# A change to a kernel

A Trainium2 kernel in raw Bass. Each change is traced through the code before it is run; then its result is given, and at the end why.

## The inputs

From the reference program:

~~~python
D_MODEL = 1024
BATCH = 1
SEQ = 1024
DEPTH = 1
GRID_W = 64
CTX_LEN = 256
HGRN_HEADS = 4
HGRN_KEY = 128
HGRN_VAL = 128
HGRN_KDIM = HGRN_HEADS * HGRN_KEY
HGRN_WIDTH = HGRN_HEADS * HGRN_VAL
CONV_WIDTH = D_MODEL - HGRN_WIDTH
CONV_KERNEL = 31
CONV_PAD = CONV_KERNEL // 2
CHUNK = 64
D_FF = (((8 * D_MODEL + 2) // 3 + 255) // 256) * 256
N_MOD = 6
EPS = 1e-6
F_MIN = 1e-30
PROJ_SIZES = (HGRN_KDIM, HGRN_KDIM, HGRN_KDIM, HGRN_WIDTH, HGRN_WIDTH, CONV_WIDTH, CONV_WIDTH)
D_IN = sum(PROJ_SIZES)
kernel_name = "hybrid_hgrn2_conformer_dit_block"
_drawn_inputs = setup_inputs
def setup_inputs(seed: int = 0) -> dict:
    key = jax.random.key(seed)
    ks = jax.random.split(key, 24)
    f32 = jnp.float32
    nrm = lambda k, shape, s: jax.random.normal(k, shape, f32) * s
    gain = lambda k, shape: 1.0 + 0.05 * jax.random.normal(k, shape, f32)
    return {
        "x": nrm(ks[0], (BATCH, SEQ, D_MODEL), 1.0),
        "c": nrm(ks[1], (BATCH, D_MODEL), 1.0),
        "ctx": nrm(ks[2], (BATCH, CTX_LEN, D_MODEL), 1.0),
        "c_ctx": nrm(ks[3], (D_MODEL,), 1.0),
        "w_mod": nrm(ks[4], (DEPTH, D_MODEL, N_MOD * D_MODEL), 0.5 * D_MODEL ** -0.5),
        "b_mod": nrm(ks[5], (DEPTH, N_MOD * D_MODEL), 0.02),
        "pre_mix_g": gain(ks[6], (DEPTH, D_MODEL)),
        "post_mix_g": gain(ks[7], (DEPTH, D_MODEL)),
        "pre_ffn_g": gain(ks[8], (DEPTH, D_MODEL)),
        "post_ffn_g": gain(ks[9], (DEPTH, D_MODEL)),
        "w_in": nrm(ks[10], (DEPTH, D_MODEL, D_IN), D_MODEL ** -0.5),
        "w_out": nrm(ks[11], (DEPTH, D_MODEL, D_MODEL), D_MODEL ** -0.5),
        "hgrn_lb_fwd": nrm(ks[12], (DEPTH, HGRN_KDIM), 1.0),
        "hgrn_lb_bwd": nrm(ks[13], (DEPTH, HGRN_KDIM), 1.0),
        "hgrn_onorm_g": gain(ks[14], (DEPTH, HGRN_VAL)),
        "conv_dw_w": nrm(ks[15], (DEPTH, CONV_KERNEL, CONV_WIDTH), CONV_KERNEL ** -0.5),
        "conv_dw_b": nrm(ks[16], (DEPTH, CONV_WIDTH), 0.02),
        "conv_ln_g": gain(ks[17], (DEPTH, CONV_WIDTH)),
        "conv_ln_b": nrm(ks[18], (DEPTH, CONV_WIDTH), 0.02),
        "ffn_w_gate": nrm(ks[19], (DEPTH, D_MODEL, D_FF), D_MODEL ** -0.5),
        "ffn_w_up": nrm(ks[20], (DEPTH, D_MODEL, D_FF), D_MODEL ** -0.5),
        "ffn_w_down": nrm(ks[21], (DEPTH, D_FF, D_MODEL), D_FF ** -0.5),
    }
def setup_inputs(seed=0):
    import zlib
    import numpy as np
    out = dict(_drawn_inputs(seed))
    spreads = {}
    factors = {'ctx': 8.0,
     'c_ctx': 8.0,
     'post_mix_g': 3.716,
     'pre_ffn_g': 2.999,
     'post_ffn_g': 3.787,
     'hgrn_onorm_g': 5.134,
     'conv_dw_b': 7.192,
     'conv_ln_g': 4.607,
     'conv_ln_b': 21.7}
    for name, (base, spread) in spreads.items():
        noise = np.random.default_rng([zlib.crc32(name.encode()), seed]).standard_normal(out[name].shape)
        drawn = base * np.exp(spread * noise) if base else spread * noise
        out[name] = __import__('jax').numpy.asarray(drawn.astype(out[name].dtype))
    for name, factor in factors.items():
        out[name] = (out[name] * factor).astype(out[name].dtype)
    return out
~~~

## The kernel

This version passes the check below. Parts that the changes do not touch are left out, as marked.

~~~python
from contextlib import ExitStack
import numpy as np
import concourse.bass as bass
from concourse import mybir
F32 = mybir.dt.float32
F32R = mybir.dt.float32r
U8 = mybir.dt.uint8
ALU = mybir.AluOpType
ACT = mybir.ActivationFunctionType
P = 128
DM = 1024
KT = DM // P
SEQ = 1024
CTX = 256
TOK = CTX + SEQ
XT, CT = SEQ // P, CTX // P
NT = XT + CT
HEADS = 4
GRID = 64
ROWS = SEQ // GRID
TAPS = 31
PAD = TAPS // 2
DFF = 2816
FT = DFF // P
EPS = 1e-6
F_MIN = 1e-30
# ... lines 27 to 32 stand in the diff
TILES = [("b", 3072), ("a", 2560), ("ff", 512), ("fb", 1024), ("q", 0), ("g", 2048), ("v", 1536)]
# ... lines 34 to 39 stand in the diff
GRING = 3
GEMM_BY = ["dve" if k in ("g", "a") else "act" for _, k, _ in UNITS]
SCAN = 3
USES = [("level", l, hf) for l in range(LEVELS + 1) for hf in range(2)]
_scan = [[("turn", g, d) for d in range(2)] for g in range(SCAN)], [[("outer", g, d) for d in range(2)] for g in range(SCAN)]
# ... lines 45 to 51 left out
LRING, LBASE = 5, 3
# ... lines 53 to 60 left out
TURN_AT, OUTER_AT = 8, 9
OUT_AT = 12
PE_STEPS = [[] for _ in UNITS]
for _i, _u in enumerate(USES):
# ... lines 65 to 75 stand in the diff
TAIL = [("sum", 0), ("sum", 1), ("part", 4, 0), ("part", 4, 1), ("part", 5, 0), ("var",), ("part", 5, 1),
        ("rb", 0), ("rb", 1), ("part", 6, 0), ("part", 6, 1), ("part", 7, 0), ("part", 7, 1)]
TAIL += [("full", t, n) for t in range(4) for n in range(2)] + [("gate", 0), ("gate", 1)]
TAIL_BY = ["dve" if u[0] in ("sum", "rb") else "act" for u in TAIL]
TAIL_AT = [0, 0, 2, 2, 3, 3, 4, 4, 4, 5, 5, 6, 6, 7, 7, 8, 8, 9, 10, 10, 11, 12, 12]
TRING = 3
LAST_EARLY = TAIL.index(("full", 3, 1))
def taps_after(after, u):
    return range(sum(after[:u]), sum(after[:u + 1]))
N_GACT, N_GDVE = GEMM_BY.count("act"), GEMM_BY.count("dve")
# ... lines 86 to 88 left out
BODY_STEPS = 41
# ... lines 90 to 95 left out
    return max(u for u, (q, kind, _) in enumerate(UNITS) if q == p and kind != "vt")
def kernel_program(nc, x, ctx, w_mod, w_in, w_out, ffn_w_gate, ffn_w_up, ffn_w_down,
                   conv_dw_w, vectors, ident_in, masks_in, out):
    with ExitStack() as es:
        free = [(nc.sbuf_base + 31) // 32 * 32]
        spot = {}
        def sb(name, shape, dt=F32, offset=None):
            if offset is None:
                offset = free[0]
                free[0] += (int(np.prod(shape[1:])) * (1 if dt == U8 else 4) + 31) // 32 * 32
            spot[name] = offset
            return nc.alloc_sbuf_tensor_at(name, shape, dt, offset=offset)
        RAW = 3
# ... lines 109 to 113 left out
        RAW0 = free[0]
# ... lines 115 to 118 left out
        ident = sb("ident", [P, P])
        masks = sb("masks", [P, LEVELS, P], U8)
        vec = sb("vec", [P, NVEC])
        taps = sb("taps", [P, 4, TAPS])
        mod = sb("mod", [P, 6, KT, 2])
        gain = sb("gain", [P, KT, 2])
        gain2 = sb("gain2", [P, KT])
        gate = sb("gate", [P, 2, KT])
        silc = sb("silc", [P, KT, 32])
# ... lines 128 to 131 left out
        ones = sb("ones", [P, P])
        eps = sb("eps", [P, 1])
        ss = sb("ss", [P, 2, NT])
        rr = sb("rr", [P, 2, NT])
# ... lines 136 to 138 left out
        hT = sb("hT", [P, 2, KT, TOK], F32R)
        A0 = spot["hT"]
        cat = sb("cat", [P, 8, SEQ])
        W0 = free[0]
        F = sb("F", [P, 2, TOK])
        K = sb("K", [P, 2, TOK])
# ... lines 145 to 147 left out
        V = sb("V", [P, NT, P])
        AT = sb("AT", [P, SEQ])
        S = sb("S", [P, 2, XT, P])
        KC = sb("KC", [P, SEQ], offset=spot["S"])
        KTok = sb("KTok", [P, 2, 3, P])
        free[0] += 1024
# ... lines 154 to 168 stand in the diff
        sig_t = sb("sigt", [P, 8, DM], offset=A0)
        WO_AT = {0: A0 + 32768, 1: A0 + 40960, 2: A0 + 49152, 3: A0 + 49152, 4: A0 + 57344, 5: A0 + 65536,
                 6: A0 + 73728, 7: RAW0 + 20480}
        wo_t = [sb(f"wo{k}", [P, 2, DM], F32R, offset=WO_AT[k]) for k in range(KT)]
        wo_in = [sb(f"woin{k}", [P, 2, DM], offset=WO_AT[k]) for k in range(KT)]
        PART_AT = [spot["conv_u"]] + [RAW0 + 4096 * i for i in range(5)] + [W0, W0 + 4096]
        part = [sb(f"part{t}", [P, DM], offset=PART_AT[t]) for t in range(XT)]
# ... lines 176 to 194 left out
        def h2_block(t, q):
            sl = slice((t % 4) * P, (t % 4 + 1) * P)
# ... lines 197 to 211 left out
        bank = [es.enter_context(nc.psum_tensor(f"bank{i}", [P, BANK], F32)) for i in range(8)]
        x1_dram = nc.dram_tensor("x1_scratch", [SEQ, DM], F32, kind="Internal").ap()
        def sem(name):
            return es.enter_context(nc.semaphore(name))
        small_in = sem("small_in")
        x_in = [sem(f"x_in{i}") for i in range(NT)]
        mod_in = [sem(f"mod_in{i}") for i in range(KT)]
        raw_in = [sem(f"raw_in{i}") for i in range(RAW)]
        x1_in = [sem(f"x1_in{i}") for i in range(3)]
        x1_store = [sem(f"x1_store{i}") for i in range(3)]
        res_in = [sem(f"res_in{i}") for i in range(XT)]
        slot_in = [sem(f"slot_in{i}") for i in range(6)]
        wo_sem = [sem(f"wo_in{i}") for i in range(KT)]
        out_done = [sem(f"out_done{i}") for i in range(XT)]
        pe_cols, cols_done, sil_sig, lb_exp = sem("pe_cols"), sem("cols_done"), sem("sil_sig"), sem("lb_exp")
# ... lines 227 to 234 stand in the diff
        k_ready, kc_ready, q_ready = sem("k_ready"), sem("kc_ready"), sem("q_ready")
        state_done, sq_ready, rs_ready, conv_done = sem("state_done"), sem("sq_ready"), sem("rs_ready"), sem("conv_done")
        tail_full, tail_act, tail_dve = sem("tail_full"), sem("tail_act"), sem("tail_dve")
        ln_centred, ln_square, ln_sum = sem("ln_centred"), sem("ln_square"), sem("ln_sum")
        ln_root, ln_rstd, ln_normed, ln_sig, ln_out = (sem("ln_root"), sem("ln_rstd"), sem("ln_normed"),
                                                       sem("ln_sig"), sem("ln_out"))
        cat_hi, cat_lo, o_hi, o_lo = sem("cat_hi"), sem("cat_lo"), sem("o_hi"), sem("o_lo")
        last_hi, last_lo, mix_sum = sem("last_hi"), sem("last_lo"), sem("mix_sum")
        g_full, g_done = sem("g_full"), sem("g_done")
        mix_full, mix_root, mix_done, x1_root = sem("mix_full"), sem("mix_root"), sem("mix_done"), sem("x1_root")
        h2_used = sem("h2_used")
        x2_ready, h2_full, h2_free, h2_hi, h2_lo = (sem("x2_ready"), sem("h2_full"), sem("h2_free"),
# ... lines 247 to 265 left out
        def first(s):
            return isinstance(s, int) and s == 0
        def cat_tile(i):
            return cat[:, bass.ds(i, 1), :].rearrange("p o n -> p (o n)")
        def tap_views(h, n):
            k = n + (n >= PAD)
            t0, t1 = max(0, PAD - k), GRID - max(0, k - PAD)
            out = cat_tile(h + 4).rearrange("p (r c) -> p r c", c=GRID)[:, :, t0:t1]
            src = conv_u[:].rearrange("p (r c) -> p r c", c=GRID)[:, :, t0 + k - PAD:t1 + k - PAD]
# ... lines 275 to 281 left out
        wm = w_mod.rearrange("l (k p) (m n) -> (l m) k p n", p=P, m=6)
        win = w_in.rearrange("l (k p) n -> (l p) k n", p=P)
        wo = w_out.rearrange("l (k p) n -> (l k) p n", p=P)
        wg = ffn_w_gate.rearrange("l (k p) n -> (l p) k n", p=P)
        wu = ffn_w_up.rearrange("l (k p) n -> (l p) k n", p=P)
        wd = ffn_w_down.rearrange("l (k p) n -> (l k) p n", p=P)
        MODS = [1, 0, 2, 3, 4, 5]
        CHUNK_AT = [1, 2, 3, 5, 6, 7]
        NCH = len(CHUNK_AT)
        SLOT = [0, 1, 2, 0, 1, 2, 1]
        SLOT_TILES = [[p for p in range(NTILE) if SLOT[p] == r] for r in range(RAW)]
        def head_fill(s, p):
            mine = SLOT_TILES[SLOT[p]]
            return s * len(mine) + (mine.index(p) + 1)
        def ffn_rounds(eng, body):
            body(0, 0)
            body(1, 1)
            with eng.Fori(0, (NGROUP - 3) // 2) as r:
                body(r * 2 + 2, 0)
                body(r * 2 + 3, 1)
            body(NGROUP - 1, (NGROUP - 1) % 2)
        def gu_no(n, j):
            return j if first(n) else n * 6 + (j - 2)
        def down_no(n, j):
# ... lines 306 to 311 stand in the diff
            sp.dma_start(vrow[0:NVEC, :], vectors).then_inc(small_in, 16)
            sp.dma_start(trow[0:TAPS, :], conv_dw_w.rearrange("l t n -> (l t) n")).then_inc(small_in, 16)
            sp.dma_start(ident[:], ident_in).then_inc(small_in, 16)
            sp.dma_start(mask32[:], masks_in).then_inc(small_in, 16)
            def load_x(t):
                n = TORD[t]
                sp.dma_start(xst[:, t, :], cf[n] if n < CT else xf[n - CT]).then_inc(x_in[t], 16)
            def load_mod(n):
                for k in range(KT):
                    if n:
                        sp.wait_ge(mod_full, (n - 1) * KT + k + 1)
                    sp.dma_start(mraw[:, k, :], wm[MODS[n], k]).then_inc(mod_in[k], 16)
            def load_chunk(c):
                if c < NCH:
                    sp.wait_ge(mod_full, 2 * KT)
                else:
                    sp.wait_ge(mod_used, c - NCH + 1)
                sp.dma_start(mraw[:, CHUNK_AT[c % NCH], :], wm[MODS[2 + c // KT], c % KT]).then_inc(chunk_in[c % NCH], 16)
            def load_tile(s, p):
                col = (s - 1) * P + (P + TILES[p][1])
                mine = SLOT_TILES[SLOT[p]]
                k = mine.index(p)
                if k:
                    sp.wait_ge(gemm_full, s * NUNIT + (last_unit(mine[k - 1]) + 1))
                elif not first(s):
# ... lines 337 to 358 stand in the diff
            def load_ffn(i, n, kind):
                row = n * 2 + int(kind[1])
                at = row if kind[0] == "d" else row * P
                at = at if isinstance(at, int) else sp.snap(at)
                if kind[0] == "d":
                    sp.dma_start(slot_raw[i][:, 1, :].rearrange("p (o n) -> p o n", o=1),
                                 wd[bass.ds(at, 1)].rearrange("o p n -> p o n")).then_inc(slot_in[i], 16)
                else:
                    w = wg if kind[0] == "g" else wu
                    sp.dma_start(slot_raw[i][:, 1, :].rearrange("p (k n) -> p k n", k=KT),
                                 w[:, :, bass.ds(at, P)]).then_inc(slot_in[i], 16)
# ... lines 370 to 417 left out
        def _(pe):
            def mm(o, l, r, start, stop):
                return pe.matmul(o, l, r, start=start, stop=stop, skip_group_check=True)
# ... lines 421 to 430 left out
            def mod_step(n, k):
                b0, bt = LBASE + 2 * n, 7
                if k < KT:
                    pe.wait_ge(mod_in[k], 16 * (n + 1))
                    for q in range(2):
                        g = 32 * (2 * (k % 2) + q)
                        ins = mm(bank[b0][g:g + 32, :], silc[:, k, :], mraw[:, k, q * BANK:(q + 1) * BANK],
                                 k < 2, k >= KT - 2)
                    ins.then_inc(mod_full, 1)
                else:
                    pe.wait_ge(mod_row, n + 1)
                    if n:
                        pe.wait_ge(mod_done, n)
                    for j in range(KT):
# ... lines 445 to 470 stand in the diff
                pe.wait_ge(act_sem if who == "act" else dve_sem, s * n + ((1 - ago) * n + k + 1))
            def project(s, u):
                p, kind, n = UNITS[u]
                b = bank[u % GRING]
                if n == 0 and kind != "vt":
                    pe.wait_ge(w_lo, s * NTILE + (p + 1))
                wait_bank(GEMM_BY, GRING, u, s, gemm_act, gemm_dve)
                def w(k):
                    return [ring[SLOT[p]][:, q, k * P:(k + 1) * P] for q in range(2)]
                if kind == "vt":
                    v = UNITS.index((p, "v", n))
                    pe.wait_ge(gemm_act, s * N_GACT + (N_GACT + ordinal(GEMM_BY, v) + 1))
                    for t in range(min(4, NT - 4 * n)):
                        ins = pe.transpose(b[:, t * P:(t + 1) * P], vT[:, n % 2, t * P:(t + 1) * P], ident[:])
                else:
# ... lines 486 to 491 stand in the diff
            def use(h, i):
                kind, a1, a2 = USES[i]
                b = bank[LBASE + i % LRING]
                wait_bank(USE_BY, LRING, i, h, use_act, use_dve)
# ... lines 496 to 527 left out
                elif kind == "o":
# ... lines 529 to 532 left out
                    for cc in range(4):
                        ch = a1 * 4 + cc
                        o = b[:, cc * P:(cc + 1) * P]
                        sl = slice(ch * P, (ch + 1) * P)
# ... lines 537 to 539 left out
                elif kind == "ssq":
                    pe.wait_ge(sq_ready, h * 2 + 2)
                    for ch in range(XT):
                        ins = mm(b[:, ch:ch + 1], AT[:, ch * P:(ch + 1) * P], ones[:, 0:1], True, True)
                else:
                    if a1 == 0:
                        pe.wait_ge(rs_ready, h + 1)
                    for cc in range(4):
# ... lines 548 to 573 stand in the diff
                u = TAIL[i]
                b = bank[i % TRING]
                if i >= TRING:
                    who = TAIL_BY[i - TRING]
                    pe.wait_ge(tail_act if who == "act" else tail_dve, ordinal(TAIL_BY, i - TRING) + 1)
                if u[0] == "sum":
                    if u[1] == 0:
                        pe.wait_ge(conv_done, HEADS)
# ... lines 582 to 713 left out
        def _(act):
# ... lines 715 to 721 left out
            def x_rms(t):
                act.wait_ge(x_in[t], 16)
                if step.n:
                    step.wait()
                step(act.activation(junk[:], xst[:, t, :], ACT.Square, accum_out=ss[:, 0, t:t + 1]))
                step.wait()
                act.activation(ss[:, 1, t:t + 1], ss[:, 0, t:t + 1], ACT.Sqrt, bias=eps[:], scale=1.0 / DM).then_inc(x_root, 1)
            def mod_rows(n):
                act.wait_ge(mod_full, KT * (n + 1))
                act.activation(mrow[:, n % 2, :], bank[LBASE + 2 * n][:], ACT.Copy).then_inc(mod_row, 1)
            act.sem_inc(gemm_act, N_GACT)
            act.sem_inc(use_act, N_UACT)
# ... lines 734 to 749 stand in the diff
                    return
                act.wait_ge(gemm_full, s * NUNIT + (u + 1))
                b = bank[u % GRING]
                sl = slice(n * BANK, (n + 1) * BANK)
                if kind in ("ff", "fb"):
# ... lines 755 to 757 left out
                    act.activation(F[:, 0 if kind == "ff" else 1, n * BANK:n * BANK + w], b[:, 0:w],
                                   ACT.Sigmoid).then_inc(gemm_act, 1)
                elif kind == "q":
                    act.activation(qraw[:, sl], b[:], ACT.Copy, scale=float(P) ** -0.5).then_inc(gemm_act, 1)
# ... lines 762 to 800 left out
            def act_body(s, gemm, rec, more):
                for u in range(NUNIT):
                    p, _, n = UNITS[u]
# ... lines 804 to 808 left out
                    if u == last_unit(NTILE - 2) + 2 and more:
                        head_hi(s + 1, 0)
                    if n == 0 and 1 <= p < NTILE - 1 and p != NTILE - 2:
                        head_hi(s, p + 1)
                    if rec:
                        for i in PE_STEPS[u]:
                            act_use(s - 1, i)
# ... lines 816 to 824 stand in the diff
                act.wait_ge(wo_sem[k], 16)
                act.activation(wo_t[k][:, 0], wo_in[k][:, 1], ACT.Copy).then_inc(o_hi, 1)
            def cat_parts(k, hf=None):
                sl = slice(0, SEQ) if hf is None else slice(hf * BANK, (hf + 1) * BANK)
                act.activation(cat_hi_t[:, k, sl], cat[:, k, sl], ACT.Copy).then_inc(cat_hi if k != 3 else last_hi, 1)
            def squares(hf):
                for j in range(4):
                    sl = slice(hf * BANK, (hf + 1) * BANK)
                    act.wait_ge(ln_centred, 4 * hf + j + 1)
                    act.activation(sig_t[:, 4 + j, sl], cat[:, 4 + j, sl], ACT.Square).then_inc(ln_square, 1)
            def ln_roots():
                i = TAIL.index(("var",))
                act.wait_ge(tail_full, i + 1)
                act.activation(lss[:, 0, :], bank[i % TRING][:, 0:XT], ACT.Sqrt, bias=eps[:],
                               scale=1.0 / BANK).then_inc(tail_act, 1)
            def swish_sig(hf):
                for j in range(4):
                    sl = slice(hf * BANK, (hf + 1) * BANK)
# ... lines 843 to 913 left out
            def mix_root_(t):
# ... lines 915 to 917 left out
                act.activation(rr[:, 1, t:t + 1], ss[:, 1, t:t + 1], ACT.Sqrt, bias=eps[:],
                               scale=1.0 / DM).then_inc(mix_root, 1)
            def x1_root_(t):
# ... lines 921 to 923 left out
                act.activation(rr[:, 0, t:t + 1], ss[:, 0, t:t + 1], ACT.Sqrt, bias=eps[:],
                               scale=1.0 / DM).then_inc(x1_root, 1)
            def h2_part(t):
# ... lines 927 to 929 left out
                for k in range(4, KT):
                    step(act.activation(h2f[:, k, :], bank[7][:, (k - 4) * P:(k - 3) * P], ACT.Identity,
                                        scale=gain2[:, k:k + 1], bias=mod[:, 3, k, 0:1]))
# ... lines 933 to 943 left out
            def act_pair(n, pair, par):
# ... lines 945 to 950 left out
                for p in range(2):
                    pos = 2 * pair + p
                    fi, hf, _ = gu_at(n, pos)
# ... lines 954 to 983 left out
            for t in range(XT):
# ... lines 985 to 988 left out
                act.activation(rr[:, 0, t:t + 1], ss[:, 0, t:t + 1], ACT.Sqrt, bias=eps[:],
                               scale=1.0 / DM).then_inc(y_root, 1)
        @block.gpsimd
        def _(pool):
            def lo_part(lo, full, hi):
                return pool.tensor_tensor(lo, full, hi.bitcast(F32), ALU.subtract)
# ... lines 995 to 1006 stand in the diff
                for p in range(NTILE):
                    head_lo(s, p)
            def wo_lo(i):
                k = WO_ORDER[i]
                pool.wait_ge(o_hi, i + 1)
                lo_part(wo_t[k][:, 1], wo_in[k][:, 1], wo_t[k][:, 0]).then_inc(o_lo, 1)
            def cat_low(i):
                k, hf = (i, None) if i < len(EARLY) else CAT_ORDER[i - len(EARLY)]
                sl = slice(0, SEQ) if hf is None else slice(hf * BANK, (hf + 1) * BANK)
                pool.wait_ge(cat_hi, i + 1)
                lo_part(cat_lo_t[:, k, sl], cat[:, k, sl], cat_hi_t[:, k, sl]).then_inc(cat_lo, 1)
# ... lines 1018 to 1045 left out
        def _(dve):
# ... lines 1047 to 1063 left out
            dve.tensor_tensor(silc[:, :, 0:2].rearrange("p k a -> p a k"), silt[:],
                              vec[:, 0:2 * KT].rearrange("p (a k) -> p a k", a=2), ALU.mult).then_inc(cols_done, 1)
# ... lines 1066 to 1070 left out
            step(dve.tensor_tensor(lb[:, 0, :], lbt[:, 0, :], lbt[:, 0, :], ALU.subtract))
            step.wait()
            step(dve.tensor_scalar(lb[:, 1, :], lb[:, 0, :], -1.0, 1.0, ALU.mult, ALU.add))
            step(dve.tensor_scalar(lb[:, 2, :], lb[:, 0, :], 1.0, -1.0, ALU.mult, ALU.add))
            def norm_x(t):
# ... lines 1076 to 1082 stand in the diff
                if n < 2:
                    c0 = n * 2 * KT
# ... lines 1085 to 1102 stand in the diff
                src, w, acc = mraw[:, CHUNK_AT[c % NCH], :], silc[:, k, 0:1], macc[:, n, :]
                if k == 0:
                    ins = dve.tensor_scalar(acc, src, w, None, ALU.mult)
                else:
# ... lines 1107 to 1131 stand in the diff
                sl = slice(n * BANK, (n + 1) * BANK)
                if kind == "g":
                    dve.wait_ge(g_sig, s * 2 + (n + 1))
                    dve.tensor_tensor(cat_tile(s)[:, sl], b[:], cat_tile(s)[:, sl], ALU.mult).then_inc(gemm_dve, 1)
                elif kind == "a":
                    dve.wait_ge(gemm_full, s * NUNIT + (u + 1))
                    dve.wait_ge(gemm_act, s * N_GACT + (N_GACT + n + 1))
                    c = cat_tile(s + 4)[:, sl]
                    dve.tensor_tensor(conv_u[:, sl], b[:], c, ALU.mult).then_inc(gemm_dve, 1)
            def conv_start(h):
                dve.wait_ge(gemm_dve, h * N_GDVE + N_GDVE + 2)
                c = cat_tile(h + 4)
                bias = vec[:, bass.ds(h + R_DWB, 1)]
                conv_last[0] = step(dve.tensor_scalar(c, conv_u[:], tap_weight(h, PAD), bias, ALU.mult, ALU.add))
            def conv_tap(h, n):
                out, src, w = tap_views(h, n)
# ... lines 1148 to 1169 left out
            def rec_level(h, l, part):
                bs = 1 << (l - 1)
                half = TOK // 2
# ... lines 1173 to 1207 left out
            def rec_states(h, g):
                for d in range(2):
                    i = USES.index(("outer", g, d))
                    dve.wait_ge(use_full, h * NUSE + (i + 1))
                    for j in range(3):
                        n = 3 * g + j
                        src = bank[LBASE + i % LRING][:, j * P:(j + 1) * P]
# ... lines 1215 to 1249 left out
            def rec_step(h, u, part):
# ... lines 1251 to 1255 left out
                elif level:
                    rec_level(h, level, part)
                elif part == 0:
                    pass
                elif OUTER_AT <= u < OUTER_AT + SCAN:
# ... lines 1261 to 1267 stand in the diff
                        rec_step(s - 1, u, 0)
                    if UNITS[u][1:] == ("a", 1):
                        conv_start(s)
                    for n in taps_after(taps, u):
# ... lines 1272 to 1290 stand in the diff
                for j in range(4):
                    c = cat[:, 4 + j, hf * BANK:(hf + 1) * BANK]
                    ins = dve.scalar_tensor_tensor(c, bank[i % TRING][:], -1.0 / BANK, c, ALU.mult, ALU.add)
                    ins.then_inc(ln_centred, 1)
                dve.wait_ge(ln_centred, 4 * hf + 4)
                dve.sem_inc(tail_dve, 1)
            def sum_squares():
# ... lines 1298 to 1300 left out
                dve.tensor_tensor(sig_t[:, 4], sig_t[:, 4], sig_t[:, 5], ALU.add).then_inc(ln_sum, 1)
# ... lines 1302 to 1304 left out
            def normed(hf):
                i = TAIL.index(("rb", hf))
                dve.wait_ge(tail_full, i + 1)
                for j in range(4):
                    c = cat[:, 4 + j, hf * BANK:(hf + 1) * BANK]
                    dve.tensor_tensor(c, bank[i % TRING][:], c, ALU.mult).then_inc(ln_normed, 1)
                dve.wait_ge(ln_normed, 4 * hf + 4)
                dve.sem_inc(tail_dve, 1)
            def swish(hf):
                for j in range(4):
                    sl = slice(hf * BANK, (hf + 1) * BANK)
                    dve.wait_ge(ln_sig, 4 * hf + j + 1)
                    dve.tensor_tensor(cat[:, 4 + j, sl], cat[:, 4 + j, sl], sig_t[:, 4 + j, sl], ALU.mult).then_inc(ln_out, 1)
# ... lines 1318 to 1324 stand in the diff
                    sum_squares()
                elif u == 3:
                    rstds()
                elif u == 4 or u == 5:
                    normed(u - 4)
                elif u == 6 or u == 7:
                    swish(u - 6)
            for hf in range(2):
                sl = slice(hf * BANK, (hf + 1) * BANK)
# ... lines 1334 to 1336 left out
            def mix_add(t):
                if t == 0:
                    dve.wait_ge(tail_act, TAIL_BY.count("act"))
                for n in range(2):
                    sl = slice(n * BANK, (n + 1) * BANK)
# ... lines 1342 to 1378 left out
            def dve_pair(n, pair, par):
# ... lines 1380 to 1390 left out
                for p in range(2):
                    pos = 2 * pair + p
                    fi, hf, _ = gu_at(n, pos)
# ... lines 1394 to 1396 left out
                    sl = slice(hf * BANK, (hf + 1) * BANK)
                    dve.tensor_tensor(mid[:, par, fi, 1, sl], mid32[:, p, :], mid[:, par, fi, 0, sl].bitcast(F32),
                                      ALU.subtract).then_inc(mid_lo, 1)
            def dve_down(n, t, banks=4, halves=(0, 1)):
                for hf in halves:
                    i = 2 * t + hf
                    b = bank[(4 + i) % 8] if banks == 8 else bank[4 + i % 4]
                    sl = slice(hf * BANK, (hf + 1) * BANK)
# ... lines 1405 to 1464 left out
~~~

## The check

Each version is built for the chip and then run in the instruction-level simulator with its race detector on. The run must end, and the outputs must be finite and agree with the reference within bounds. A version can fail by a data race, a semaphore race, a deadlock, NaN or inf, wrong values, a read of memory that it has not written, or a refusal by the build. The simulator fills memory that was never written with NaN and refuses most reads of bytes that still belong to an earlier tile. The race detector takes semaphore waits and drains, with what follows from them, as order. Queue order serves between TensorE's matmuls and transposes, except in the row-tile case below; on another engine it does not order a compute instruction's write after an earlier compute instruction's read, whatever the distance. It also counts as data races, when nothing orders them, two engines on one PSUM bank and 32-partition quadrant, reads included; two matmuls from different row tiles of one tiling mode into one bank and quadrant; and two Pool instructions in which different Q7 cores both read or both write the same 16 partitions, the cores being counted from each operand's start partition. A wait on an engine's compute instruction covers its earlier compute instructions. Most reads of SBUF or PSUM bytes last written under another tensor's name are refused, padding included.

## Change 1, to the kernel above

~~~diff
--- before.py
+++ after.py
@@ -27,6 +27,8 @@
 BANK = 512
 LEVELS = 7
 TORD = list(range(CT, NT)) + list(range(CT))
+GROUPS = [range(0, 4), range(4, 8), range(8, 10)]
+XBANK = [0, 1, 2, 4, 6, 3, 5, 7] + [3 + r % 5 for r in range(16)]
 R_C, R_CC, R_BM, R_PREM, R_PREF, R_POSTM, R_POSTF, R_LBF, R_LBB, R_DWB, R_LNG, R_LNB, R_ON = (
     0, 8, 16, 64, 72, 80, 88, 96, 100, 104, 108, 112, 116)
 NVEC = 117
@@ -34,6 +36,7 @@
 NTILE = len(TILES)
 UNITS = [(p, kind, n) for p, (kind, _) in enumerate(TILES)
          for n in range(3 if kind in ("ff", "fb", "v") else 2)]
+UNITS[1], UNITS[2] = UNITS[2], UNITS[1]
 UNITS.insert(-1, (NTILE - 1, "vt", 0))
 UNITS += [(NTILE - 1, "vt", 1), (NTILE - 1, "vt", 2)]
 NUNIT = len(UNITS)
@@ -65,11 +68,12 @@
     _at = {"level": LEVEL_AT[_u[1] % 8], "turn": TURN_AT + _u[1], "outer": OUTER_AT + _u[1], "o": OUT_AT,
            "ssq": OUT_AT + 1, "rb": OUT_AT + 2}[_u[0]]
     PE_STEPS[_at].append(_i)
-CHUNKS_AFTER = [4, 4, 4, 4, 4, 4, 4, 4]
-TAPS_FIRST = [0, 0, 0, 0, 0, 0, 0, 0, 3, 3, 3, 3, 3, 3, 2, 2, 2, 2, 2, 2]
+CHUNKS_FIRST = [0, 2, 2, 2, 2, 2, 2, 2, 2]
+CHUNK_LATE = [3, 5, 7, 9, 11, 13, 15, 17]
+TAPS_FIRST = [0, 0, 0, 1, 1, 1, 1, 1, 1, 3, 3, 3, 3, 2, 2, 2, 2, 2, 2, 0]
 TAPS_AFTER = [0, 0, 0, 0, 1, 1, 1, 1, 3, 2, 4, 4, 3, 3, 3, 3, 0, 1, 0, 0]
 assert sum(TAPS_FIRST) == sum(TAPS_AFTER) == TAPS - 1
-assert sum(CHUNKS_AFTER) == 4 * KT
+assert sum(CHUNKS_FIRST) == 2 * KT and len(CHUNK_LATE) == KT
 WO_ORDER = [0, 1, 2, 4, 5, 6, 7, 3]
 CAT_ORDER = [(k, hf) for hf in range(2) for k in range(4, 8)]
 EARLY = [0, 1, 2]
@@ -154,15 +158,16 @@
         conv_u = sb("conv_u", [P, SEQ])
         assert free[0] <= nc.sbuf_usable_end, (free[0], nc.sbuf_usable_end)
         xst = sb("xst", [P, NT, DM], offset=W0)
-        xfull = sb("xfull", [P, 2, KT, P], offset=W0 + 40960)
+        xfull = sb("xfull", [P, 4, BANK], offset=W0 + 40960)
         vrow = sb("vrow", [P, P], offset=W0 + 49152)
         trow = sb("trow", [P, 4 * P], offset=W0 + 49152 + 512)
         junk = sb("junk", [P, DM], offset=W0 + 49152 + 2560)
         mask32 = sb("mask32", [P, LEVELS, P], offset=W0 + 49152 + 2560 + 4096)
         mraw = sb("mraw", [P, KT, DM], offset=spot["cat"])
         mrow = sb("mrow", [P, 2, BANK], offset=A0 + 32768)
-        macc = sb("macc", [P, 4, DM], offset=spot["K"])
+        macc = sb("macc", [P, 2, DM], offset=spot["K"])
         vT = sb("vT", [P, 2, BANK], offset=RAW0 + RAW * 2 * DM * 4)
+        diag = sb("diag", [P, 8, P], offset=RAW0 + RAW * 2 * DM * 4)
         arena = sb("arena", [P, 28 * DM], offset=A0)
         cat_hi_t = sb("cathi", [P, 8, DM], F32R, offset=A0)
         cat_lo_t = sb("catlo", [P, 8, DM], F32R, offset=spot["cat"])
@@ -227,8 +232,9 @@
         mod_full, mod_row, mod_turned, mod_done = (sem("mod_full"), sem("mod_row"), sem("mod_turned"),
                                                    sem("mod_done"))
         chunk_in, mod_used = [sem(f"chunk_in{i}") for i in range(6)], sem("mod_used")
-        x_root, xn_ready, xp_full, xp_free = sem("x_root"), sem("xn_ready"), sem("xp_full"), sem("xp_free")
-        h_hi, h_lo = sem("h_hi"), sem("h_lo")
+        x_root, xn_ready, xp_full = sem("x_root"), sem("xn_ready"), sem("xp_full")
+        x_hi, x_full = sem("x_hi"), sem("x_full")
+        lo_dve, lo_pool, late_in = sem("lo_dve"), sem("lo_pool"), sem("late_in")
         w_hi, w_lo = sem("w_hi"), sem("w_lo")
         gemm_full, gemm_act, gemm_dve, g_sig = sem("gemm_full"), sem("gemm_act"), sem("gemm_dve"), sem("g_sig")
         use_full, use_act, use_dve = sem("use_full"), sem("use_act"), sem("use_dve")
@@ -306,6 +312,12 @@
             if last(n):
                 return 6 * NGROUP - 2 + j
             return n * 6 + (8 + j)
+        def x_part(i):
+            g, k = i // KT, i % KT
+            t0, n = TORD[GROUPS[g][0]] * P, len(GROUPS[g]) * P
+            a = 1 if g == 2 else 0
+            return (slice(t0, t0 + n), bank[XBANK[i]][:, 0:n], xfull[:, i % 4, 0:n],
+                    gain[:, k, a:a + 1], mod[:, 0, k, a:a + 1])
         block = es.enter_context(nc.Block())
         @block.sync
         def _(sp):
@@ -337,22 +349,42 @@
                     sp.wait_ge(gemm_full, s * NUNIT + (last_unit(mine[-1]) + 1 - NUNIT))
                 sp.dma_start(ring_in[SLOT[p]][:, 1, :].rearrange("p (k n) -> p k n", k=KT),
                              win[:, :, bass.ds(col, P)]).then_inc(raw_in[SLOT[p]], 16)
+            def load_late(s, k):
+                sp.wait_ge(mod_used, s * KT + (KT + k))
+                sp.dma_start(mraw[:, 7, :].rearrange("p (o n) -> p o n", o=1),
+                             wm[bass.ds(sp.snap(s + 3), 1), k].rearrange("o p n -> p o n")).then_inc(late_in, 16)
             load_mod(0)
-            for t in range(2):
+            for t in range(4):
                 load_x(t)
-                load_tile(0, t)
+            load_tile(0, 0)
             load_mod(1)
-            for t in range(2, NT):
+            load_tile(0, 1)
+            for t in range(4, NT):
                 load_x(t)
             load_tile(0, 2)
-            for c in range(4 * KT):
-                if c in (12, 18, 24):
-                    load_tile(0, c // 6 + 1)
+            for c in range(2 * KT):
+                if c in (10, 12):
+                    load_tile(0, c // 2 - 2)
                 load_chunk(c)
+            load_tile(0, 5)
+            load_tile(1, 0)
             load_tile(0, 6)
-            with sp.Fori(1, HEADS) as s:
-                for p in range(NTILE):
-                    load_tile(s, p)
+            with sp.Fori(1, HEADS - 1) as s:
+                load_tile(s, 1)
+                load_tile(s, 2)
+                load_late(s, 0)
+                load_tile(s, 3)
+                load_tile(s, 4)
+                load_late(s, 1)
+                load_tile(s, 5)
+                for k in range(2, 5):
+                    load_late(s, k)
+                load_tile(s, 6)
+                load_tile(s + 1, 0)
+                for k in range(5, KT):
+                    load_late(s, k)
+            for p in range(1, NTILE):
+                load_tile(HEADS - 1, p)
             sp.wait_ge(gemm_full, HEADS * NUNIT)
             for k in WO_ORDER[:-1]:
                 sp.dma_start(wo_in[k][:, 1, :], wo[k]).then_inc(wo_sem[k], 16)
@@ -445,26 +477,31 @@
                         c0 = n * 2 * KT + 2 * j
                         ins = mm(bank[bt][:, c0:c0 + 2], mrow[:, n % 2, (j % 4) * P:(j % 4 + 1) * P], sel[:, j // 4, :], True, True)
                     ins.then_inc(mod_turned, 1)
-            def mod_sum(n):
-                pe.wait_ge(mod_used, (n - 1) * KT)
+            def mod_sum(s, src, out):
+                pe.wait_ge(mod_used, s * KT + 2 * KT)
                 for j in range(KT):
-                    ins = mm(bank[LBASE + n - 2][:, j:j + 1], macc[:, n - 2, j * P:(j + 1) * P], ones[:, 0:1], True, True)
+                    ins = mm(out[:, j:j + 1], src[:, j * P:(j + 1) * P], ones[:, 0:1], True, True)
                 ins.then_inc(mod_turned, 1)
+            def turn_x(i):
+                g, k = i // KT, i % KT
+                if k == 0:
+                    pe.wait_ge(xn_ready, GROUPS[g][-1] + 1)
+                earlier = [j for j in range(i) if XBANK[j] == XBANK[i]]
+                if earlier:
+                    pe.wait_ge(x_hi, earlier[-1] + 1)
+                    pe.wait_ge(x_full, earlier[-1] + 1)
+                for c, t in enumerate(GROUPS[g]):
+                    ins = mm(bank[XBANK[i]][:, c * P:(c + 1) * P], xst[:, t, k * P:(k + 1) * P], diag[:, t % 8, :],
+                             True, True)
+                ins.then_inc(xp_full, 1)
             pe.wait_ge(cols_done, 2)
-            for n in range(2):
-                for k in range(KT + 1):
-                    mod_step(n, k)
-            def turn_x(t):
-                pe.wait_ge(xn_ready, t + 1)
-                for half in range(2):
-                    n = 2 * t + half
-                    if n >= 4:
-                        pe.wait_ge(xp_free, n - 3)
-                    for k in range(4):
-                        kk = half * 4 + k
-                        ins = pe.transpose(bank[LBASE + n % 4][:, k * P:(k + 1) * P], xst[:, t, kk * P:(kk + 1) * P],
-                                           ident[:])
-                    ins.then_inc(xp_full, 1)
+            for k in range(KT + 1):
+                mod_step(0, k)
+            for k in range(KT + 1):
+                mod_step(1, k)
+                if k == 3:
+                    for i in range(5):
+                        turn_x(i)
             def wait_bank(by, ring, i, s, act_sem, dve_sem):
                 who, k, ago = ring_wait(by, ring, i)
                 n = by.count(who)
@@ -486,6 +523,9 @@
                     t0 = n * BANK if kind in ("ff", "fb", "v") else CTX + n * BANK
                     wd_ = min(BANK, TOK - t0)
                     for k in range(KT):
+                        if first(s) and u in (0, 2, 4):
+                            i = u // 2 * KT + k
+                            pe.wait_ge(lo_pool if i % 2 else lo_dve, i // 2 + 1)
                         ins = product(b[:, 0:wd_], w(k), [hT[:, q, k, t0:t0 + wd_] for q in range(2)],
                                       k == 0, k == KT - 1)
                 ins.then_inc(gemm_full, 1)
@@ -548,26 +588,30 @@
                         ins = mm(b[:, cc * P:(cc + 1) * P], view(hss, XT + a1 * 4 + cc, [(0, P)]), ident[:],
                                  True, True)
                 ins.then_inc(use_full, 1)
-            for t in range(7):
-                turn_x(t)
-            pe.wait_ge(h_lo, 4)
+            for i in range(5, KT):
+                turn_x(i)
             project(0, 0)
-            for t in range(7, NT):
-                turn_x(t)
-            for u in range(1, NUNIT):
-                if u == 1 or u == 4:
-                    pe.wait_ge(h_lo, 8 if u == 1 else NT)
+            project(0, 1)
+            for i in range(KT, 3 * KT):
+                turn_x(i)
+            for u in range(2, NUNIT):
                 project(0, u)
-            pe.wait_ge(xp_free, 2 * NT)
-            pe.wait_ge(mod_done, 2)
-            for n in range(2, 6):
-                mod_sum(n)
-            pe.wait_ge(mod_done, 6)
-            with pe.Fori(1, HEADS) as s:
+                if u == 13:
+                    mod_sum(-1, macc[:, 0], bank[LBASE])
+            mod_sum(0, macc[:, 1], bank[(NUNIT - 1) % GRING][:, 2 * P:])
+            def pe_step(s, row):
                 for u in range(NUNIT):
+                    if u == (NUNIT - 1) % GRING:
+                        pe.wait_ge(mod_done, s + 3)
                     project(s, u)
                     for i in PE_STEPS[u]:
                         use(s - 1, i)
+                if row:
+                    mod_sum(s, cat[:, 3], bank[(NUNIT - 1) % GRING][:, 2 * P:])
+            pe.wait_ge(mod_done, 3)
+            with pe.Fori(1, HEADS - 1) as s:
+                pe_step(s, True)
+            pe_step(HEADS - 1, False)
             pe.wait_ge(gemm_act, (HEADS + 1) * N_GACT)
             pe.wait_ge(gemm_dve, (HEADS + 1) * N_GDVE)
             def tail(i):
@@ -734,16 +778,28 @@
             def head_hi(s, p):
                 act.wait_ge(raw_in[SLOT[p]], head_fill(s, p) * 16)
                 act.activation(ring[SLOT[p]][:, 0], ring_in[SLOT[p]][:, 1], ACT.Copy).then_inc(w_hi, 1)
+            def part_hi(i):
+                sl, src, _, scale, shift = x_part(i)
+                act.wait_ge(mod_done, 2)
+                act.wait_ge(xp_full, i + 1)
+                act.activation(hT[:, 0, i % KT, sl], src, ACT.Identity, scale=scale, bias=shift).then_inc(x_hi, 1)
             mod_rows(0)
-            for t in range(2):
+            for t in range(4):
                 x_rms(t)
-                head_hi(0, t)
+            head_hi(0, 0)
             mod_rows(1)
-            for t in range(NT):
-                if t + 2 < NT:
-                    x_rms(t + 2)
-                act.wait_ge(xp_free, 2 * t + 2)
-                act.activation(hT[:, 0, :, TORD[t] * P:(TORD[t] + 1) * P], xfull[:, t % 2], ACT.Copy).then_inc(h_hi, 1)
+            for i in range(KT):
+                part_hi(i)
+            for t in range(4, 8):
+                if t == 5:
+                    head_hi(0, 1)
+                x_rms(t)
+            for i in range(KT, 2 * KT):
+                part_hi(i)
+                if i % KT in (3, 5):
+                    x_rms(7 + i % KT // 2)
+            for i in range(2 * KT, 3 * KT):
+                part_hi(i)
             def evac(s, u):
                 p, kind, n = UNITS[u]
                 if kind == "a":
@@ -816,9 +872,10 @@
                         if u in LEVEL_AT[:-1]:
                             level_keys(s - 1, LEVEL_AT.index(u) + 1)
             act_body(0, True, False, True)
-            act.wait_ge(mod_used, 4 * KT)
+            act.wait_ge(mod_used, 2 * KT)
             with act.Fori(1, HEADS - 1) as s:
                 act_body(s, True, True, True)
+            act.wait_ge(mod_turned, 6)
             act_body(HEADS - 1, True, True, False)
             def wo_hi(i):
                 k = WO_ORDER[i]
@@ -995,12 +1052,14 @@
             def head_lo(s, p):
                 pool.wait_ge(w_hi, s * NTILE + (p + 1))
                 lo_part(ring[SLOT[p]][:, 1], ring_in[SLOT[p]][:, 1], ring[SLOT[p]][:, 0]).then_inc(w_lo, 1)
-            for p in range(2):
-                head_lo(0, p)
-            for t in range(NT):
-                pool.wait_ge(h_hi, t + 1)
-                sl = slice(TORD[t] * P, (TORD[t] + 1) * P)
-                lo_part(hT[:, 1, :, sl], xfull[:, t % 2], hT[:, 0, :, sl]).then_inc(h_lo, 1)
+            for g in range(3):
+                if g < 2:
+                    head_lo(0, g)
+                for i in range(g * KT + 1, (g + 1) * KT, 2):
+                    sl, _, full, _, _ = x_part(i)
+                    pool.wait_ge(x_full, i + 1)
+                    pool.wait_ge(x_hi, i + 1)
+                    lo_part(hT[:, 1, i % KT, sl], full, hT[:, 0, i % KT, sl]).then_inc(lo_pool, 1)
             for p in range(2, NTILE):
                 head_lo(0, p)
             with pool.Fori(1, HEADS) as s:
@@ -1076,7 +1135,9 @@
                 dve.wait_ge(x_root, t + 1)
                 step(dve.reciprocal(rr[:, 0, t:t + 1], ss[:, 1, t:t + 1]))
                 step.wait()
-                dve.tensor_scalar(xst[:, t, :], xst[:, t, :], rr[:, 0, t:t + 1], None, ALU.mult).then_inc(xn_ready, 1)
+                if t >= 8:
+                    dve.wait_ge(xp_full, KT)
+                dve.tensor_scalar(diag[:, t % 8, :], ident[:], rr[:, 0, t:t + 1], None, ALU.mult).then_inc(xn_ready, 1)
             def mod_take(n):
                 m = MODS[n]
                 dve.wait_ge(mod_turned, n + 1)
@@ -1085,18 +1146,33 @@
                     dve.tensor_tensor(mod[:, m], bank[7][:, c0:c0 + 2 * KT].rearrange("p (k a) -> p k a", a=2),
                                       view(vec, R_BM + m * KT, [(1, KT), (0, 2)]), ALU.add).then_inc(mod_done, 1)
                 else:
-                    dve.tensor_tensor(mod[:, m, :, 0], bank[LBASE + n - 2][:, 0:KT],
+                    dve.tensor_tensor(mod[:, m, :, 0], bank[LBASE][:, 0:KT],
                                       vec[:, R_BM + m * KT:R_BM + (m + 1) * KT], ALU.add).then_inc(mod_done, 1)
                 dve.wait_ge(mod_done, n + 1)
-                one = mod[:, m, :, 0]
                 if m == 1:
                     step(dve.scalar_tensor_tensor(gain[:], mod[:, m], 1.0, view(vec, R_PREM, [(1, KT), (0, 2)]),
                                                   ALU.add, ALU.mult))
-                elif m == 4:
-                    step(dve.scalar_tensor_tensor(gain2[:], one, 1.0, vec[:, R_PREF:R_PREF + KT], ALU.add, ALU.mult))
-                elif m in (2, 5):
-                    g, r0 = (0, R_POSTM) if m == 2 else (1, R_POSTF)
-                    step(dve.tensor_tensor(gate[:, g], one, vec[:, r0:r0 + KT], ALU.mult))
+                elif m == 2:
+                    step(dve.tensor_tensor(gate[:, 0], mod[:, m, :, 0], vec[:, R_POSTM:R_POSTM + KT], ALU.mult))
+            def late_take(s):
+                dve.wait_ge(mod_turned, s + 3)
+                b = bank[(NUNIT - 1) % GRING][:, 2 * P:2 * P + KT]
+                dve.tensor_tensor(mod[:, bass.ds(s + 2, 1), :, 0:1], b.rearrange("p (o k a) -> p o k a", o=1, a=1),
+                                  vec[:, bass.ds(s * KT + (R_BM + 2 * KT), KT)].rearrange("p (o k a) -> p o k a", o=1, a=1),
+                                  ALU.add).then_inc(mod_done, 1)
+            def late_gains():
+                dve.wait_ge(mod_done, 6)
+                step(dve.scalar_tensor_tensor(gain2[:], mod[:, 4, :, 0], 1.0, vec[:, R_PREF:R_PREF + KT], ALU.add, ALU.mult))
+                step(dve.tensor_tensor(gate[:, 1], mod[:, 5, :, 0], vec[:, R_POSTF:R_POSTF + KT], ALU.mult))
+            def late_chunk(s, k):
+                dve.wait_ge(late_in, s * (16 * KT) + 16 * (k + 1 - KT))
+                src, w, acc = mraw[:, 7, :], silc[:, k, 0:1], cat[:, 3]
+                if k == 0:
+                    ins = dve.tensor_scalar(acc, src, w, None, ALU.mult)
+                else:
+                    dve.wait_ge(mod_used, s * KT + (KT + k))
+                    ins = dve.scalar_tensor_tensor(acc, src, w, acc, ALU.mult, ALU.add)
+                ins.then_inc(mod_used, 1)
             def mod_chunk(c):
                 dve.wait_ge(chunk_in[c % NCH], 16 * (c // NCH + 1))
                 n, k = c // KT, c % KT
@@ -1107,25 +1183,33 @@
                     dve.wait_ge(mod_used, c)
                     ins = dve.scalar_tensor_tensor(acc, src, w, acc, ALU.mult, ALU.add)
                 ins.then_inc(mod_used, 1)
-            norm_x(0)
-            norm_x(1)
+            def part_full(i):
+                _, src, full, scale, shift = x_part(i)
+                dve.wait_ge(xp_full, i + 1)
+                if i >= 4 and i % 2:
+                    dve.wait_ge(lo_pool, (i - 4) // 2 + 1)
+                elif i >= 4:
+                    dve.wait_ge(lo_dve, (i - 4) // 2 + 1)
+                dve.tensor_scalar(full, src, scale, shift, ALU.mult, ALU.add).then_inc(x_full, 1)
+            def part_lo(i):
+                sl, _, full, _, _ = x_part(i)
+                dve.wait_ge(x_full, i + 1)
+                dve.wait_ge(x_hi, i + 1)
+                dve.tensor_tensor(hT[:, 1, i % KT, sl], full, hT[:, 0, i % KT, sl].bitcast(F32),
+                                  ALU.subtract).then_inc(lo_dve, 1)
             mod_take(0)
+            for t in GROUPS[0]:
+                norm_x(t)
             mod_take(1)
             step.wait()
-            for t in range(NT):
-                a = 1 if TORD[t] < CT else 0
-                for k in range(KT):
-                    if k % 4 == 0:
-                        dve.wait_ge(xp_full, 2 * t + k // 4 + 1)
-                    if k == 0 and t >= 2:
-                        dve.wait_ge(h_lo, t - 1)
-                    ins = dve.tensor_scalar(xfull[:, t % 2, k, :],
-                                            bank[LBASE + (2 * t + k // 4) % 4][:, (k % 4) * P:(k % 4 + 1) * P],
-                                            gain[:, k, a:a + 1], mod[:, 0, k, a:a + 1], ALU.mult, ALU.add)
-                    if k % 4 == 3:
-                        ins.then_inc(xp_free, 1)
-                if t + 2 < NT:
-                    norm_x(t + 2)
+            for g in range(3):
+                if g:
+                    for t in GROUPS[g]:
+                        norm_x(t)
+                for i in range(g * KT, (g + 1) * KT, 2):
+                    part_full(i)
+                    part_full(i + 1)
+                    part_lo(i)
             def take(s, u):
                 _, kind, n = UNITS[u]
                 b = bank[u % GRING]
@@ -1261,7 +1345,7 @@
                     rec_states(h, u - OUTER_AT)
                 else:
                     rec_out(h, u)
-            def dve_body(s, rec, taps):
+            def dve_body(s, rec, taps, more):
                 for u in range(NUNIT):
                     take(s, u)
                     if rec:
@@ -1272,19 +1356,24 @@
                         conv_tap(s, n)
                     if rec:
                         rec_step(s - 1, u, 1)
+                        if u == 0:
+                            late_take(s)
+                        if more and u in CHUNK_LATE:
+                            late_chunk(s, CHUNK_LATE.index(u))
                     else:
-                        for c in taps_after(CHUNKS_AFTER, u):
+                        for c in taps_after(CHUNKS_FIRST, u):
                             mod_chunk(c)
+                        if u == 15:
+                            mod_take(2)
                 conv_end()
-            dve_body(0, False, TAPS_FIRST)
-            for n in range(2, 6):
-                mod_take(n)
+            dve_body(0, False, TAPS_FIRST, True)
             base = step.n
-            with dve.Fori(1, HEADS) as s:
+            with dve.Fori(1, HEADS - 1) as s:
                 step.base, step.n = s * BODY_STEPS + (base - BODY_STEPS), 0
-                dve_body(s, True, TAPS_AFTER)
+                dve_body(s, True, TAPS_AFTER, True)
                 assert step.n == BODY_STEPS, step.n
-            step.base, step.n = base + (HEADS - 1) * BODY_STEPS, 0
+            step.base, step.n = base + (HEADS - 2) * BODY_STEPS, 0
+            dve_body(HEADS - 1, True, TAPS_AFTER, False)
             def centre(hf):
                 i = TAIL.index(("sum", hf))
                 dve.wait_ge(tail_full, i + 1)
@@ -1318,7 +1407,9 @@
             for u in range(OUT_AT + 3):
                 rec_step(HEADS - 1, u, 0)
                 rec_step(HEADS - 1, u, 1)
-                if u == 1:
+                if u == 0:
+                    late_gains()
+                elif u == 1:
                     centre(0)
                     centre(1)
                 elif u == 2:
~~~

### Trace

1. Hunks in order.
- Constants: `GROUPS`, `XBANK` (PSUM bank of each of 24 turned x parts). `UNITS[1]` and `UNITS[2]` swap. `CHUNKS_FIRST`, `CHUNK_LATE` and new `TAPS_FIRST`.
- SBUF: `xfull` becomes [P,4,512], `macc` halves, and `diag` [P,8,P] shares the address of `vT`.
- Semaphores: `xp_free`, `h_hi`, `h_lo` go; `x_hi`, `x_full`, `lo_dve`, `lo_pool`, `late_in` come.
- SP: new load order, `load_late` into `mraw[:, 7]`.
- PE: `mod_sum(s, src, out)`, `turn_x(i)` as matmuls with `diag`, waits per k in `project`, `pe_step` with `mod_sum` into bank `(NUNIT - 1) % GRING`, columns from 256.
- ACT: `part_hi`, new waits `mod_used, 2 * KT` and `mod_turned, 6`.
- Pool: the odd `lo_part`s.
- DVE: `diag`, `mod_take`, `late_take`, `late_gains`, `late_chunk`, `part_full`, `part_lo`, `more`.

2. Unit numbers. Tiles give b 2, a 2, ff 3, fb 3, q 2, g 2, v 3 = 17, plus three vt = 20 = `NUNIT`. After the swap: 0 b0, 1 a0, 2 b1, 3 a1, 4-6 ff, 7-9 fb, 10-11 q, 12-13 g, 14-15 v, 16 vt0, 17 v2, 18 vt1, 19 vt2. `(NUNIT - 1) % GRING` = 1. The asserts: 2*8 = 16 chunks and 8 late ones; TAPS_FIRST sums 6+12+12 = 30 = TAPS-1. These close.

3. Does a0 at unit 1 have its operand? `take` waits `gemm_act` at N_GACT+1, the b0 evacuation, which is unit 0. a1 at unit 3 waits for b1, unit 2. Closed.

4. SBUF: `xfull` is 4*512*4 = 8192 bytes at W0+40960, ending at W0+49152 where `vrow` starts. `diag` is 8*128*4 = 4096 bytes, the size of `vT`. `norm_x` for t of 8 and 9 waits `xp_full, KT` before it rewrites diag 0 and 1; those belong to group 0, whose eight parts are then done. The matmul `xst.T @ diag` gives the transposed and scaled x, as the old transpose did. Closed.

5. Part banks. `XBANK` starts 0, 1, 2, 4, 6, 3, 5, 7; parts 8 to 23 cycle 3..7. `turn_x` waits for `x_hi` and `x_full` of the last earlier part on the bank, but only `if earlier`. Parts 0 to 7 have no earlier part, so each needs another guard for its bank's previous user.
- Parts 0-4 on banks 0, 1, 2, 4, 6 run after `mod_step(1, 3)`. Modulation uses `b0, bt = LBASE + 2 * n, 7`, so banks 3, 5 and 7. The earlier users of 0, 1, 2, 4 and 6, if any, stand in unprinted lines.
- Part 5 on bank 3: ACT's `mod_rows(0)` read it. `mod_step(1, 8)` waits `mod_row, 2`, which covers it. Part 6 on bank 5: the same wait covers `mod_rows(1)`.
- Part 7 on bank 7: `mod_step(1, 8)` writes columns 16..31 of bank 7 and increments `mod_turned` to 2. DVE's `mod_take(1)` then waits `mod_turned, n + 1` = 2 and reads `bank[7][:, c0:c0 + 2 * KT]`, raising `mod_done` to 2.

6. Does PE wait for that read before `turn_x(7)`? The waits of PE after the last modulation matmul are listed. `mod_step` itself has `pe.wait_ge(mod_done, n)` with n = 1, which is the first take only. `for i in range(5, KT): turn_x(i)` has k = 5, 6, 7, so no `xn_ready` wait, and `earlier` is empty for all three. The `xn_ready` wait of part 0 asks for 4, which DVE raises in `norm_x` before `mod_take(1)` starts. So no wait on PE covers `mod_take(1)`'s read. Part 7's matmuls write bank 7, columns 0..511, on all 128 partitions, while DVE may still be reading columns 16..31. It is an overlap of bytes as well as a bank conflict. The Trainium skill's PSUM page says a bank is to be guarded by semaphore, and that a PE write with a VectorE access in one bank and quadrant is an error that hardware does not arbitrate. The removed `turn_x` used `LBASE + n % 4`, banks 3 to 6, so bank 7 was never touched there. ACT's `part_hi` does wait `mod_done, 2`, but its readings come after PE's write. Finding: an unordered write after read on bank 7.

7. Second place: `mod_sum` into bank 1. Unit 19 is vt2, in bank 19 % 3 = 1; it fills `min(4, 10 - 8)` = 2 blocks, columns 0..255. `mod_sum(0, macc[:, 1], bank[1][:, 256:])` writes columns 256..263, so the bytes are disjoint. `GEMM_BY[19]` is "act", so ACT empties bank 1 after `gemm_full` reaches 20. `mod_sum` waits only `mod_used, 0 * 8 + 16`. DVE reaches 16 after unit 8 (8 units times 2 chunks), long before. No wait for `gemm_act` stands between `project(0, 19)` and the eight matmuls. PE's write and ACT's read of bank 1 on all quadrants are therefore unordered, and the check counts that as a race whatever the columns. The same recurs after `pe_step(1, True)`, where the wait is `mod_used` 24, the late chunk at DVE unit 17. The body of the vt evacuation is left out, but PE's side has no wait that any of its lines could satisfy.

8. DVE's `late_take(1)` reads bank 1 after `mod_turned, 4` (2 steps, `mod_sum(-1)`, `mod_sum(0)`); this too is not ordered against ACT's vt2 read by the lines in sight. In the other direction PE waits `mod_done, s + 3` = 4 before unit 1 of the loop body, which closes reuse of bank 1.

9. `mod_sum(-1)` into bank 3 after unit 13: the last part there is 23 (3 + 15 % 5). Unit 4 waited `lo_pool` for part 23, and Pool waited `x_full` and `x_hi` of 23, so both reads are done. Closed.

10. Late chunks: `late_in` for s=1, k=0 is 128+16*(1-8) = 16, and for s=2, k=7 is 256. `load_late` waits `mod_used` 16+k, one load outstanding. `cat[:, 3]` is overwritten at (2,0) after `late_take(2)` waited `mod_turned` 5, hence after `mod_sum(1)`. ACT's wait `mod_turned, 6` is met by `mod_sum(2)`, so head 3 does not touch cat 3 or cat 7 early. `mod_done` ends at 2+1+3 = 6 for `late_gains`. Closed.

11. Deadlock: SP's `load_late(s, 4)` waits chunk 3, at DVE unit 9, while tile 6, needed at unit 14, follows; `load_late(s, 7)` needs chunk 6 at unit 15, by which point tile 6 is loaded. No cycle appears.

12. Weighing: two places lack an order. Bank 7 at part 7 is met first, in the prologue, and overlaps bytes; bank 1 at vt2 follows on every head that has a `mod_sum`. Neither depends on timing for a detector that takes waits and drains as order. Values would probably come out right where timing is lucky, and build and waits look sound. The forecast is a data race on PSUM.

Verdict before the run: it fails with a data race (chance of passing: 4 in 100).

### Result

The version failed with a data race.

~~~text
PsumBankConflict: PSUM bank conflict (core 0): DVE READ(bank7) and the earlier PE WRITE(bank7) both use PSUM bank 7, partitions 0-31, and nothing orders them: the earlier instruction is PE instruction #82 and engine DVE is only synchronized with PE instructions through #73.
Prior Instruction I-711 :  PE Matmult out=[dt.float32@bank7_set:[[512, 128], [1, 128]]] in=[dt.float32@diag_97_set:[[1024, 128], [1, 128]], dt.float32@xst_87_set+896:[[10240, 128], [1, 128]]] start_tensor_calc=True stop_tensor_calc=True tile_size=(128, 128) tile_position=(0, 0) 
Current Instruction I-6729 : DVE TensorTensor wait:S[mod_turned]>=2 out=[dt.float32@mod_59_set:[[96, 128], [1, 16]]] in=[dt.float32@bank7_set+16:[[512, 128], [1, 16]], dt.float32@vec_57_set+16:[[117, 128], [1, 8], [0, 2]]] op=AluOpType.add  update:S[mod_done]++1
~~~

## Trying a fix

Steps 5 and 6 found it: `bank7_set+16` is `mod_take(1)`'s read, and PE #82 on `xst_87_set+896` is part 7, beyond #73. PE must wait `mod_done` 2. Step 7's bank 1 needs `gemm_act`; `macc[:, 1]` likewise lacks a wait before DVE probably rewrites its alias `K`.

~~~diff
--- before.py
+++ after.py
@@ -589,4 +589,5 @@
                                  True, True)
                 ins.then_inc(use_full, 1)
+            pe.wait_ge(mod_done, 2)
             for i in range(5, KT):
                 turn_x(i)
@@ -599,4 +600,5 @@
                 if u == 13:
                     mod_sum(-1, macc[:, 0], bank[LBASE])
+            pe.wait_ge(gemm_act, 2 * N_GACT)
             mod_sum(0, macc[:, 1], bank[(NUNIT - 1) % GRING][:, 2 * P:])
             def pe_step(s, row):
@@ -608,4 +610,5 @@
                         use(s - 1, i)
                 if row:
+                    pe.wait_ge(gemm_act, s * N_GACT + 2 * N_GACT)
                     mod_sum(s, cat[:, 3], bank[(NUNIT - 1) % GRING][:, 2 * P:])
             pe.wait_ge(mod_done, 3)
@@ -1368,4 +1371,5 @@
                 conv_end()
             dve_body(0, False, TAPS_FIRST, True)
+            dve.wait_ge(mod_turned, 4)
             base = step.n
             with dve.Fori(1, HEADS - 1) as s:
~~~

`mod_done` 2 is raised before DVE needs part 7, so that wait cannot cycle. `gemm_act` starts at `N_GACT` and gains `N_GACT` per head, so both thresholds mean unit 19 is emptied. `mod_turned` 4 needs only head 0's work and the load of head 1's tile 0, which also stands before the loops. The remaining risk is a race in left-out lines, chiefly reuse of the overlaid SBUF regions, that the first fault hid. Chance of passing: 77 in 100.

The patched version failed with a data race.

~~~text
PsumBankConflict: PSUM bank conflict (core 0): DVE READ(bank0) and the earlier Activation READ(bank0) both use PSUM bank 0, partitions 0-31, and nothing orders them: the earlier instruction is Activation instruction #14 and engine DVE is only synchronized with Activation instructions through #13. Two engines may not access one 2048-byte PSUM bank within the same 32-partition quadrant at the same time, reads included and whether or not their bytes overlap (here partitions 0-127 on Activation and 0-127 on DVE): the bank is one single-ported RAM per partition and the hardware does not arbitrate. On trn2 the NEFF runs to completion and NRT reports TRAINIUM_NC_ERROR_TYPE_PSUM_COLLISION (NRT_EXEC_COMPLETED_WITH_ERR, code 1004), a colliding read can return corrupted data and a colliding Activation or DVE write is mostly dropped; measured for every pairing of a PE write, an Activation read or write and a DVE read or write in one block, clean across quadrants and across banks. Order the two with a semaphore wait, or put them on different banks. (neuron-cc's scheduler fences such pairs, in a p
~~~

### A second try, on top of the first

The run no longer shows the bank 7 conflict; another fault that it hid now shows. The cut message names an Activation read of bank 0, instruction #14, and a DVE read synchronized with Activation only through #13. These match `part_hi(0)` and `part_full(0)`: both take `bank[XBANK[0]]` from `x_part` and wait only for `xp_full`, besides `mod_done` on ACT and the slot waits on DVE. Change 1 made ACT read each turned part directly, where it formerly copied `xfull` after `xp_free`. All 24 parts have the slip. One wait in `part_full(i)` for `x_hi` at `i + 1` puts DVE's read after ACT's. Reversing the order would also serve, but ACT's `part_hi(i)` needs nothing from DVE's `part_full(i)` or later work, so this direction cannot cycle.

~~~diff
--- before.py
+++ after.py
@@ -1190,4 +1190,5 @@
                 _, src, full, scale, shift = x_part(i)
                 dve.wait_ge(xp_full, i + 1)
+                dve.wait_ge(x_hi, i + 1)
                 if i >= 4 and i % 2:
                     dve.wait_ge(lo_pool, (i - 4) // 2 + 1)
~~~

ACT raises `x_hi` once per part in index order, so `i + 1` covers exactly the ACT read of part `i`. `part_hi` needs only `mod_done` 2 and `xp_full`, and PE's reuse wait concerns earlier parts, so no cycle appears. PE already waits both counts before reusing a bank. What remains is a race in left-out lines or in the overlaid memory of the later heads, which neither run has reached. Chance of passing: 77 in 100.

The patched version passed the check.

The run confirms that the waits for `mod_done` and `x_hi` end the two reported conflicts; the patched version was not run on a chip. They cure both faults. Given up are the concurrent ACT and DVE reads of a part, and an early start of parts 5 and 6. The `gemm_act` and `mod_turned` waits were never tested alone, and the latter rests on a guess at left-out lines that write `K`.

## Why change 1 failed

The check bans two unordered engines in one PSUM bank and 32-partition quadrant; the Trainium skill's PSUM page states the same hazard. Before the change the x parts stayed on banks 3 to 6, so the first fault could not arise. A chip can be harmed: the bytes are overwritten before or during the read, or a collision is raised.

The second fault falls under the same rule, which counts two reads: waiting for one PE signal orders neither reader against the other. Before the change only DVE read the turned parts from PSUM; ACT took its copy from SBUF.

The trace in hindsight. Step 6 decided the first fault, with the right bank, columns and missing wait.

Step 12, "two places lack an order", is false: at least three do. The second run reported one that the trace had not found, `part_hi(i)` on ACT against `part_full(i)` on DVE. The patched version makes `part_full` wait `x_hi`.

Step 7's bank 1 race was not reported by any run. In the patched version PE waits `gemm_act` before `mod_sum(0)` and before the `mod_sum` in `pe_step`. That also meets step 8's doubt, since `late_take` waits for the `mod_turned` that this `mod_sum` raises. Steps 5, 7 and 8 left some lines unseen; the failing runs settle banks 7 and 0, not bank 1.

To carry over. When a prologue moves work onto new PSUM banks and guards reuse only among its own items, look up each bank's last users from the preceding phase and find the wait that orders each of them. Also check whether two engines evacuate one bank after the same semaphore with nothing that orders one of them after the other.
